# A change to a kernel

A Trainium2 kernel in Tile. Each change is traced through the code before it is run; then its result is given, and at the end why.

## The inputs

From the reference program:

~~~python
D_MODEL = 1024
BATCH = 1
SEQ = 512
DEPTH = 1
EPS = 1e-6
A_GROUPS = 8
A_GROUP_DIM = D_MODEL // A_GROUPS
A_WIDTH = A_GROUPS * A_GROUP_DIM
CHUNK = 128
B_HEADS = 8
B_HEAD_DIM = D_MODEL // 16
B_V_DIM = 2 * B_HEAD_DIM
QK_WIDTH = B_HEADS * 2 * B_HEAD_DIM
B_WIDTH = B_HEADS * B_V_DIM
Q_BLOCK = 128
IN_COLS = 2 * A_WIDTH + 2 * QK_WIDTH + B_WIDTH
N_GROUPS = 4
EXPERTS_PER_GROUP = 8
N_EXPERTS = N_GROUPS * EXPERTS_PER_GROUP
TOP_K = 2
D_EXPERT = D_MODEL // 4
MOE_BLOCK = 128
CHUNK_2 = 64
SB_BLOCK = 128
DN_HEADS = 4
DN_DK = 128
DN_DV = 128
DN_CONV = 4
SB_HEADS = 8
SB_DH = 64
DN_WIDTH = DN_HEADS * DN_DV
SB_WIDTH = SB_HEADS * SB_DH
N_BRANCH = 2
A_QKV1 = 2 * DN_HEADS * DN_DK + DN_WIDTH
A_Z1 = A_QKV1 + DN_WIDTH
A_B1 = A_Z1 + DN_HEADS
A_A1 = A_B1 + DN_HEADS
B_QKV1 = A_A1 + 3 * SB_WIDTH
B_Z1 = B_QKV1 + SB_WIDTH
G1 = B_Z1 + N_BRANCH * D_MODEL
PROJ_WIDTH = G1
_drawn_inputs = setup_inputs
def setup_inputs(seed=0):
    out = dict(first_inputs(seed))
    for name, value in second_inputs(seed + 1).items():
        if name != "x":
            out[name + "_2"] = value
    return out
def setup_inputs(seed=0):
    import zlib
    import numpy as np
    out = dict(_drawn_inputs(seed))
    spreads = {}
    factors = {'v_norm_g': 3.841,
     'b_s': 3.051,
     'q_norm_g': 4.395,
     'k_norm_g': 2.943,
     'lambda_k1': 5.281,
     'lambda_q2': 5.657,
     'sub_norm_g': 4.047,
     'b_gate': 3.865,
     'b_rg': 6.009,
     'b_re': 4.889,
     'norm_gain_2': 5.877,
     'b_gate_2': 8.0,
     'dn_out_gain_2': 8.0,
     'sb_q_gain_2': 8.0,
     'sb_k_gain_2': 8.0}
    for name, (base, spread) in spreads.items():
        noise = np.random.default_rng([zlib.crc32(name.encode()), seed]).standard_normal(out[name].shape)
        drawn = base * np.exp(spread * noise) if base else spread * noise
        out[name] = __import__('jax').numpy.asarray(drawn.astype(out[name].dtype))
    for name, factor in factors.items():
        out[name] = (out[name] * factor).astype(out[name].dtype)
    return out
~~~

## The kernel

This version passes the check below. Parts that the changes do not touch are left out, as marked.

~~~python
import math
from contextlib import ExitStack, contextmanager, nullcontext
import concourse.bass as bass
import concourse.tile as tile
from concourse import mybir
from concourse._compat import with_exitstack
from concourse.masks import make_identity
F = mybir.dt.float32
R = mybir.dt.float32r
I32 = mybir.dt.int32
BF = mybir.dt.bfloat16
AF = mybir.ActivationFunctionType
OP = mybir.AluOpType
AX = mybir.AxisListType
PSUM = bass.MemoryType.PSUM
P = 128
# ... lines 17 to 23 left out
    K.tc.cur_priority = value
    yield
    K.tc.cur_priority = old
def rsqrt_newton(K, out, src, scale, n, tag, eng=None):
# ... lines 28 to 32 left out
    nc.vector.tensor_scalar(v, src, scale, EPS, op0=OP.mult, op1=OP.add)
    ti = t.bitcast(I32)
    nc.vector.tensor_scalar(ti, v.bitcast(I32), 1, None, op0=OP.logical_shift_right)
    nc.vector.tensor_scalar(y.bitcast(I32), ti, -1.0, float(0x5F3759DF), op0=OP.mult, op1=OP.add)
    for it in range(3):
        eng.tensor_mul(t, y, y)
        eng.tensor_mul(t, t, v)
        eng.tensor_scalar(t, t, -0.5, 1.5, op0=OP.mult, op1=OP.add)
        eng.tensor_mul(out if it == 2 else y, t, y)
def split_scaled(K, H, L, src, gain):
    K.nc.scalar.activation(H, src, AF.Copy, scale=gain)
    K.nc.vector.scalar_tensor_tensor(L, src, gain, H.bitcast(F), op0=OP.mult, op1=OP.subtract)
def split_plain(K, H, L, src):
    K.nc.scalar.copy(H, src)
    return K.nc.vector.tensor_sub(L, src, H.bitcast(F))
def load_w(K, W, n0, width, nk, name, hook=None):
    parts = []
    for q in range(0, nk, 4):
        raw = K.wp.tile([P, 4, width], F, name=f"raw_{name}_{q}", tag="raw", bufs=K.nraw)
        K.nc.sync.dma_start(raw, W[q * P:(q + 4) * P, n0:n0 + width].rearrange("(c p) n -> p c n", p=P))
# ... lines 53 to 56 left out
def dense(K, xs, W, n0, nk, evac, name, stationary="x", width=512, hook=None):
    nc = K.nc
    raws = load_w(K, W, n0, width, nk, name, hook)
    acc = [K.psd.tile([P, 512], F, name=f"acc_{name}_{t}", tag="acc") for t in range(4)]
    for k in range(0, nk, 2):
        wH = K.wp.tile([P, 2, width], R, name=f"wH_{name}_{k}", tag="wH", bufs=K.nwh)
        wL = K.wp.tile([P, 2, width], R, name=f"wL_{name}_{k}", tag="wL", bufs=K.nwh)
        split_plain(K, wH, wL, raws[k // 4][:, k % 4:k % 4 + 2])
        for kk in range(2):
            d = k + kk
            H, L = xs(d)
            for t in range(4):
                ts = slice(t * P, t * P + P)
                s, e = d == 0, d == nk - 1
                if stationary == "x":
                    nc.tensor.matmul(acc[t][:, :width], H[:, ts], wH[:, kk], start=s, stop=False)
                    nc.tensor.matmul(acc[t][:, :width], H[:, ts], wL[:, kk], start=False, stop=False)
                    nc.tensor.matmul(acc[t][:, :width], L[:, ts], wH[:, kk], start=False, stop=e)
                else:
                    nc.tensor.matmul(acc[t], wH[:, kk, ts], H, start=s, stop=False)
                    nc.tensor.matmul(acc[t], wH[:, kk, ts], L, start=False, stop=False)
                    nc.tensor.matmul(acc[t], wL[:, kk, ts], H, start=False, stop=e)
    for t in range(4):
        evac(t, acc[t])
def transpose_x(K, x, rcol, gcol, hs, name):
    nc = K.nc
    src = [K.t8.tile([P, 4, 512], F, name=f"xn_{name}{n}", tag="t8") for n in range(2)]
# ... lines 84 to 86 left out
    for d in range(8):
# ... lines 88 to 90 left out
        H, L = hs(d)
        split_scaled(K, H, L, ps, gcol[:, d:d + 1])
def row_rms(K, src, out, name):
    nc = K.nc
    ss = K.sm.tile([P, 4, 2], F, name=f"ss_{name}", tag="ss")
    for t in range(4):
        for half in range(2):
            junk = K.sp.tile([P, 512], F, name=f"junk_{name}_{half}_{t}", tag="junk", bufs=2)
            nc.scalar.activation(junk, src[half][:, t], AF.Square, accum_out=ss[:, t, half:half + 1])
# ... lines 100 to 112 left out
        K.c_off[key] = (cols, off)
# ... lines 114 to 117 left out
def consts_early(K, I):
    K.ident = K.cp.tile([P, P], F, name="ident")
    make_identity(K.nc, K.ident)
    K.c_off = {}
# ... lines 122 to 124 left out
    K.cc = colf
    const_cols(K, I, "a", [("g1", I["norm1_g"][0].rearrange("(c p) -> c p", p=P))], K.nc.scalar)
def consts(K, I):
# ... lines 128 to 130 left out
    const_cols(K, I, "b", [
        ("gq", I["q_norm_g"]), ("gk", I["k_norm_g"]), ("gsub", I["sub_norm_g"]), ("gv", I["v_norm_g"][0]),
        ("bg", seg("b_gate")), ("g2", seg("norm2_g")), ("g3", seg("norm_gain_2")), ("bg2", seg("b_gate_2")),
        ("gdn", I["dn_out_gain_2"]), ("cw", I["conv_w_2"][0].rearrange("k (c p) -> (k c) p", p=P)),
        ("gsq", I["sb_q_gain_2"]), ("gsk", I["sb_k_gain_2"])], nc.sync)
    for key, n, f in (("gq", 1, 0.125), ("gsq", 1, 0.125), ("gsub", 1, 0.8), ("gdn", 1, 0.5), ("bg", 16, 0.5),
                      ("bg2", 16, 0.5)):
        nc.vector.tensor_scalar_mul(K.cc(key, 0, n), K.cc(key, 0, n), f)
def alibi(K):
    nc = K.nc
    base_i = K.sp.tile([P, 512], I32, name="base_i", tag="junk", bufs=2)
# ... lines 142 to 147 left out
def neg_lambda(K, I):
    nc = K.nc
    lamv = K.sp.tile([P, 4, 64], F, name="lamv", tag="junk", bufs=2)
    for j, nm in enumerate(("lambda_q1", "lambda_k1", "lambda_q2", "lambda_k2")):
# ... lines 152 to 155 left out
    nc.vector.tensor_reduce(ls, lp, axis=AX.X, op=OP.add)
    nc.scalar.activation(ls, ls, AF.Exp)
    nlam = K.sm.tile([P, 1], F, name="nlam")
    nc.vector.scalar_tensor_tensor(nlam, ls[:, 1:2], -0.2, ls[:, 0:1], op0=OP.add, op1=OP.subtract)
    return nlam
def first_attention(K, I, hs, filler):
# ... lines 162 to 164 left out
    def load_half(hh):
        tok = {}
        ssq = {}
        for nm, n0 in (("q", 2048), ("k", 3072)):
            T = K.t8.tile([P, 4, 512], F, name=f"{nm}tok{hh}", tag="t8")
            ss = K.sm.tile([P, 4, 8], F, name=f"ss{nm}{hh}")
            def ev(t, acc, T=T, ss=ss, nm=nm):
                nc.scalar.copy(T[:, t], acc)
                junk = K.sp.tile([P, 512], F, name=f"jk{nm}{hh}{t}", tag="junk", bufs=2)
                nc.scalar.activation(junk, acc, AF.Square)
                nc.vector.tensor_reduce(ss[:, t], junk.rearrange("p (g d) -> p g d", d=64), axis=AX.X, op=OP.add)
            dense(K, hs, w_in, n0 + 512 * hh, 8, ev, f"{nm}{hh}")
# ... lines 177 to 185 left out
        V = K.t8.tile([P, 4, 512], F, name=f"vtok{hh}", tag="t8")
        def evv(t, acc):
            if t % 2:
                nc.scalar.copy(V[:, t], acc)
            else:
                nc.vector.tensor_copy(V[:, t], acc)
        dense(K, hs, w_in, 4096 + 512 * hh, 8, evv, f"v{hh}")
        return tok["q"], tok["k"], V
    def scores(hh, j, Q, Kt):
# ... lines 195 to 197 left out
        for i, (src, g) in enumerate(((Q, "gq"), (Kt, "gk"))):
# ... lines 199 to 201 left out
            split_scaled(K, qk[:, 2 * i], qk[:, 2 * i + 1], ps, K.cc(g))
        bias = K.sp.tile([P, 512], F, name=f"bias{h}", tag="bias", bufs=2)
        nc.vector.tensor_scalar_mul(bias, base, 2.0 ** -(h + 1))
# ... lines 205 to 208 left out
        for b in range(4):
            Ln = P * (b + 1)
            for c in range(2):
# ... lines 212 to 214 left out
                nc.tensor.matmul(ps[:, :Ln], qk[rs, 0, bs], qk[rs, 2, :Ln], start=True, stop=False)
                nc.tensor.matmul(ps[:, :Ln], qk[rs, 0, bs], qk[rs, 3, :Ln], start=False, stop=False)
                nc.tensor.matmul(ps[:, :Ln], qk[rs, 1, bs], qk[rs, 2, :Ln], start=False, stop=True)
                nc.vector.tensor_tensor_reduce(
                    out=s[:, c, offs[b]:offs[b] + Ln], in0=ps[:, :Ln], in1=bias[:, 512 - Ln:],
                    op0=OP.add, op1=OP.max, scale=1.0, scalar=-3.0e38, accum_out=mx[:, b, c:c + 1])
        nc.vector.tensor_scalar_mul(mx, mx, -1.0)
        for b in range(4):
            for c in range(2):
                sl = s[:, c, offs[b]:offs[b] + P * (b + 1)]
                nc.scalar.activation(sl, sl, AF.Exp, bias=mx[:, b, c:c + 1], accum_out=sums[:, c, b:b + 1])
# ... lines 226 to 228 left out
        nc.vector.scalar_tensor_tensor(coef, sums[:, 0], K.nlam, rec[:, 1], op0=OP.mult, op1=OP.mult)
        return h, cs, s, rec, coef, offs
    def mix(st, V, O):
        h, cs, s, rec, coef, offs = st
        pso = K.psb.tile([P, 4, P], F, name=f"pso{h}", tag="ob", bufs=1)
        for b in range(4):
            sl = slice(offs[b], offs[b] + P * (b + 1))
            nc.vector.scalar_tensor_tensor(s[:, 0, sl], s[:, 1, sl], coef[:, b:b + 1], s[:, 0, sl],
                                           op0=OP.mult, op1=OP.add)
# ... lines 238 to 241 left out
            if b % 2:
                nc.scalar.copy(aT[:, :b + 1], pst[:, :b + 1])
# ... lines 244 to 248 left out
    def finish(hh, O):
        ss = K.sm.tile([P, 4, 4], F, name=f"sso{hh}")
        for t in range(4):
            junk = K.sp.tile([P, 512], F, name=f"jo{hh}{t}", tag="jo", bufs=1)
            nc.scalar.activation(junk, O[:, t], AF.Square)
            nc.vector.tensor_reduce(ss[:, t], junk.rearrange("p (g d) -> p g d", d=P), axis=AX.X, op=OP.add)
# ... lines 255 to 259 left out
    def yb_half(hh, O):
        H = K.t8.tile([P, 4, 512], R, name=f"ybH{hh}", tag="t8")
        L = K.t8.tile([P, 4, 512], R, name=f"ybL{hh}", tag="t8")
        for j in range(4):
# ... lines 264 to 266 left out
            split_scaled(K, H[:, j], L[:, j], ps, K.cc("gsub"))
        return H, L
    halves = []
    tok = load_half(0)
    for hh in range(2):
# ... lines 272 to 274 left out
        if True:
            O = K.t8.tile([P, 4, 512], F, name=f"otok{hh}", tag="t8")
# ... lines 277 to 284 left out
        K.tc.cur_priority = p0 + 20000
        tok = nxt
    return halves, nxt
def gate_values(K, I, hs):
    nc = K.nc
    Vs = []
    for n in range(2):
        V = K.t8.tile([P, 4, 512], F, name=f"va{n}", tag="t8")
        ss = K.sm.tile([P, 4, 4], F, name=f"ssva{n}")
        def ev(t, acc):
            nc.scalar.copy(V[:, t], acc)
            junk = K.sp.tile([P, 512], F, name=f"jva{n}{t}", tag="junk", bufs=2)
            nc.scalar.activation(junk, acc, AF.Square)
            nc.vector.tensor_reduce(ss[:, t], junk.rearrange("p (g d) -> p g d", d=P), axis=AX.X, op=OP.add)
        dense(K, hs, I["w_in"][0], 1024 + 512 * n, 8, ev, f"va{n}")
# ... lines 300 to 306 left out
def gating(K, I, hs, Vs):
# ... lines 308 to 312 left out
    for q in range(2):
# ... lines 314 to 316 left out
        nc.scalar.copy(wsT[:, 4 * q:4 * q + 4], ps)
# ... lines 318 to 320 left out
    for n in range(2):
        z = K.sp.tile([P, 4, 512], F, name=f"z{n}", tag="s", bufs=2)
        for gg in range(4):
# ... lines 324 to 327 left out
            nc.vector.scalar_tensor_tensor(
                z[:, gg].rearrange("p (t s) -> p t s", s=P), ps, K.cc("gv", g),
                wb[:, 1, g:g + 1].to_broadcast((P, 4, P)), op0=OP.mult, op1=OP.add)
        H = K.t8.tile([P, 4, 512], R, name=f"yaH{n}", tag="t8")
        L = K.t8.tile([P, 4, 512], R, name=f"yaL{n}", tag="t8")
        def evu(t, acc):
            nc.vector.tensor_mul(z[:, t], acc, z[:, t])
            split_plain(K, H[:, t], L[:, t], z[:, t])
        dense(K, hs, I["w_in"][0], 512 * n, 8, evu, f"u{n}", stationary="w")
        ya.append((H, L))
    return ya
def gate_unit(K, hs, Wg, g0, bkey, n, br, pool, tag):
    nc = K.nc
    g = pool.tile([P, 4, 512], F, name=f"g_{bkey}{br}{n}", tag=tag)
    def evg(t, acc):
        with after(K):
            nc.scalar.activation(g[:, t], acc, AF.Tanh, bias=K.cc(bkey, 8 * br + 4 * n + t), scale=0.5)
        nc.vector.tensor_scalar(g[:, t], g[:, t], 0.5, 0.5, op0=OP.mult, op1=OP.add)
    dense(K, hs, Wg, g0 + 1024 * br + 512 * n, 8, evg, f"g{bkey}{br}{n}", stationary="w")
    return g
def up_unit(K, ys, Wu, nk, g, m, bkey, n, br):
    nc = K.nc
    def evu(t, acc):
        if br == 0:
# ... lines 352 to 355 left out
    dense(K, ys, Wu, 512 * n, nk, evu, f"up{bkey}{br}{n}", stationary="w")
def split_merged(K, ms, bkey):
    out = []
    for n in range(2):
        H = K.t8.tile([P, 4, 512], R, name=f"mH_{bkey}{n}", tag="t8")
        L = K.t8.tile([P, 4, 512], R, name=f"mL_{bkey}{n}", tag="t8")
        for t in range(0, 4, 2):
            split_plain(K, H[:, t:t + 2], L[:, t:t + 2], ms[n][:, t:t + 2])
        out.append((H, L))
# ... lines 365 to 367 left out
def first_block(K, I, dbg):
# ... lines 369 to 371 left out
    for half in range(2):
        t = K.t8.tile([P, 4, 512], F, name=f"x{half}", tag="t8")
# ... lines 374 to 377 left out
    K.alibi = alibi(K)
# ... lines 379 to 381 left out
    for half in range(2):
        h.append((K.t8.tile([P, 4, 512], R, name=f"hH{half}", tag="t8"),
                  K.t8.tile([P, 4, 512], R, name=f"hL{half}", tag="t8")))
    hs = sel(h)
    transpose_x(K, xs, r, K.cc("g1", 0, 8), hs, "h1")
    yb, Vs = first_attention(K, I, hs, lambda: gate_values(K, I, hs))
    consts2(K)
    router_consts(K)
    ya = gating(K, I, hs, Vs)
    ms = []
    for n in range(2):
        m = K.sp.tile([P, 4, 512], F, name=f"m1{n}", tag="s", bufs=2)
        for br, (ys, Wu) in enumerate(((ya, "w_up_a"), (yb, "w_up_b"))):
            g = gate_unit(K, hs, I["w_gate"][0], 0, "bg", n, br, K.t8r, "t8r")
            up_unit(K, sel(ys), I[Wu][0], 8, g, m, "bg", n, br)
# ... lines 397 to 399 left out
def out_and_logits(K, I, m, xr):
# ... lines 401 to 404 left out
    nc.vector.tensor_mul(wr, wr, bcast3(K.cc("g2", 0, 8), 36))
    K.br = K.cp.tile([P, 36], F, name="br")
    nc.scalar.dma_start(K.br[:, 0:4], I["b_rg"].to_broadcast((P, 4)))
    nc.scalar.dma_start(K.br[:, 4:36], I["b_re"].to_broadcast((P, 32)))
    gg = K.t8r.tile([P, 2, 1024], F, name="g2b", tag="t8r")
    K.g2b = gg[:, 0]
    nc.scalar.dma_start(K.g2b, I["norm2_g"].to_broadcast((P, 1024)))
    G2 = K.t8r.tile([P, 2, 1024], F, name="G2", tag="t8r")
    K.Gs = [G2[:, 0], G2[:, 1], gg[:, 1]]
    for G in K.Gs:
        nc.gpsimd.memset(G, 0.0)
    K.h2d = K.dp.tile([512, 1024], F, name="x1d")
    K.ss2 = K.sm.tile([P, 4, 2], F, name="ss_n2")
    K.pre = {}
    def prefetch(e):
        K.pre[e] = moe_weights(K, I, e)
    x1, K.lgh = [], []
    for n in range(2):
        xo = K.t8.tile([P, 4, 512], F, name=f"x1_{n}", tag="t8")
        nc.gpsimd.dma_start(xo, xr[:, :, 512 * n:512 * n + 512])
        if m is not None:
            def ev(t, acc):
                nc.vector.tensor_add(xo[:, t], acc, xo[:, t])
            dense(K, sel(m), I["w_out"][0], 512 * n, 8, ev, f"o1{n}", hook=lambda: prefetch(0) if n else None)
# ... lines 429 to 433 left out
        for d in range(4):
# ... lines 435 to 437 left out
            if d % 2:
                nc.scalar.copy(xT[:, d], ps)
            else:
                nc.vector.tensor_copy(xT[:, d], ps)
        for t in range(4):
            junk = K.sp.tile([P, 512], F, name=f"jn2{n}{t}", tag="jo", bufs=1)
            nc.scalar.activation(junk, xo[:, t], AF.Square, accum_out=K.ss2[:, t, n:n + 1])
# ... lines 445 to 459 left out
        K.lgh = lgh
# ... lines 461 to 463 left out
def router_consts(K):
    nc, V = K.nc, K.nc.vector
    it = K.sp.tile([P, 2, P], I32, name="it", tag="junk", bufs=2)
# ... lines 467 to 469 left out
    K.slot = K.cp.tile([P, P], F, name="slot")
    V.tensor_copy(K.slot, it[:, 0])
    K.pj = K.cp.tile([P, 9], F, name="pj")
    V.tensor_copy(K.pj, it[:, 1, 0:9])
    pf = K.pj[:, 0:1]
    K.mh = K.cp.tile([P, 2], F, name="mh")
    V.tensor_scalar(K.mh[:, 0:1], pf, 64.0, None, op0=OP.is_lt)
    V.tensor_scalar(K.mh[:, 1:2], pf, 64.0, None, op0=OP.is_ge)
    K.Cb = K.cp.tile([P, 4, 16, 7], BF, name="Cb")
# ... lines 479 to 481 left out
    K.ustr = K.cp.tile([P, 2, P], BF, name="ustr")
    V.tensor_sub(K.ustr[:, 0], K.uinc, K.ident)
    V.tensor_copy(K.ustr[:, 1], K.ones)
    K.JJ = K.cp.tile([P, 64], F, name="JJ")
    V.tensor_add(K.JJ, K.ident[:, 0:64], K.ident[:, 64:128])
def router(K):
# ... lines 488 to 503 left out
    V = nc.vector
# ... lines 505 to 508 left out
    V.tensor_add(lg, lg, bc(K.br.unsqueeze(1), (4, 36)))
# ... lines 510 to 512 left out
        V.tensor_reduce(mx, src, axis=AX.X, op=OP.max)
        V.tensor_tensor(oh, src, bc(mx.unsqueeze(3), (4, g, n)), op=OP.is_equal)
        V.tensor_mul(oh, oh, bc(jf[:, :n].unsqueeze(1).unsqueeze(1), (4, g, n)))
        V.tensor_reduce(fi, oh, axis=AX.X, op=OP.min)
        V.tensor_tensor(oh, oh, bc(fi.unsqueeze(3), (4, g, n)), op=OP.is_equal)
# ... lines 518 to 523 left out
    V.scalar_tensor_tensor(le2, oh1, NEG, le, op0=OP.mult, op1=OP.add)
# ... lines 525 to 542 left out
    K.posm = K.cp.tile([P, 4, 32], F, name="posm")
    big = tmp(4, 32)
    V.tensor_scalar(big.rearrange("p t e -> p (t e)"), Mv, -1.0e6, 1.0e6, op0=OP.mult, op1=OP.add)
# ... lines 546 to 553 left out
    K.gi = K.cp.tile([P, 16], I32, name="gi")
    K.ti = K.cp.tile([P, 16], I32, name="ti")
    K.rs = K.cp.tile([P, 16], F, name="rslot")
    for k0, nk in ((0, 2), (2, 14)):
        psd = K.psb.tile([P, nk, 7], F, name=f"psdisp{k0}", tag="b", bufs=3)
# ... lines 559 to 570 left out
    K.mxi = K.cp.tile([P, 1], I32, name="mxi")
# ... lines 572 to 574 left out
    nc.scalar.activation(eg, eg, AF.Exp)
    gate = tmp(4)
    V.tensor_reduce(gate, eg, axis=AX.X, op=OP.add)
# ... lines 578 to 581 left out
    V.tensor_reduce(e2, d12, axis=AX.X, op=OP.add)
    nc.scalar.activation(e2, e2, AF.Exp)
# ... lines 584 to 586 left out
    K.cw = K.cp.tile([P, 2, 4], F, name="cw")
    V.tensor_mul(K.cw[:, 0], gate, den)
    V.tensor_mul(K.cw[:, 1], K.cw[:, 0], e2)
def slot_index(K, sb, gi, ti, rs, nk, nm):
    V = K.nc.vector
    f = K.sm.tile([P, 2, nk], F, name=f"sidx{nm}")
    V.scalar_tensor_tensor(f[:, 0], sb[:, :, 1], 128.0, sb[:, :, 0], op0=OP.mult, op1=OP.add)
    V.tensor_scalar(f[:, 0], f[:, 0], 1.0, 4096.0, op0=OP.mult, op1=OP.add)
# ... lines 595 to 597 left out
    V.tensor_scalar(f[:, 1], sb[:, :, 2], K.mh[:, 0:1], None, op0=OP.mult)
    V.scalar_tensor_tensor(f[:, 1], sb[:, :, 3], K.mh[:, 1:2], f[:, 1], op0=OP.mult, op1=OP.add)
    V.scalar_tensor_tensor(f[:, 1], f[:, 0], 2.0, f[:, 1], op0=OP.mult, op1=OP.add)
    V.tensor_copy(ti, f[:, 1])
def moe_weights(K, I, e, dyn=False):
# ... lines 603 to 606 left out
        nm = "d"
# ... lines 608 to 610 left out
        nm = str(e)
    w13 = []
    for q in range(2):
        t = K.t8.tile([P, 4, 512], F, name=f"w13_{nm}_{q}", tag="t8")
# ... lines 615 to 619 left out
        w2 = K.wp.tile([P, 2, 1024], F, name=f"w2_{nm}", tag="raw", bufs=K.nraw)
    else:
        w2 = K.t8.tile([P, 2, 1024], F, name=f"w2_{nm}", tag="t8")
# ... lines 623 to 625 left out
    K.nc.gpsimd.indirect_dma_start(out=G, out_offset=None, in_=K.h2d[:, :],
                                   in_offset=bass.IndirectOffsetOnAxis(ap=idx, axis=0),
                                   bounds_check=511, oob_is_err=False)
def scatter_rows(K, Y, idx):
    K.nc.gpsimd.indirect_dma_start(out=K.yd[:, :], out_offset=bass.IndirectOffsetOnAxis(ap=idx, axis=0),
                                   in_=Y, in_offset=None, bounds_check=1023, oob_is_err=False)
def pack_rows(K, G, rs, nm):
    nc = K.nc
    nc.vector.scalar_tensor_tensor(G, G, rs, K.g2b, op0=OP.mult, op1=OP.mult)
    S = K.sp.tile([P, 8, 2, 2, 64], R, name=f"S{nm}", tag="s", bufs=2)
    for q in range(2):
# ... lines 637 to 639 left out
        H, L = S[:, 4 * q:4 * q + 4, :, 0], S[:, 4 * q:4 * q + 4, :, 1]
        nc.scalar.copy(H, ps)
        nc.vector.tensor_sub(L, ps, H.bitcast(F))
    return S
def expert_in(K, S, js, w13, nm, mid=None):
    nc = K.nc
    acc = [K.psd.tile([P, 512], F, name=f"acc_e{nm}{j}", tag="acc") for j in js]
    for k in range(0, 8, 2):
        wH = K.wp.tile([P, 2, 512], R, name=f"ewH{nm}_{k}", tag="wH", bufs=K.nwh)
        wL = K.wp.tile([P, 2, 512], R, name=f"ewL{nm}_{k}", tag="wL", bufs=K.nwh)
        spl = split_plain(K, wH, wL, w13[k // 4][:, k % 4:k % 4 + 2])
# ... lines 651 to 656 left out
        K.last_in = mm
        if mid is not None and k == 2:
            with K.tc.issue_after(spl.ins), K.tc.issue_after(mm.ins):
                mid()
    out = []
    for a, j in zip(acc, js):
        pre = K.sp.tile([P, 512], F, name=f"pre{nm}{j}", tag="bias", bufs=2)
        nc.scalar.copy(pre, a)
# ... lines 665 to 667 left out
        th = K.sp.tile([P, 2, 64], F, name=f"th{nm}{j}", tag="th", bufs=2)
        nc.scalar.activation(th, pm[:, 0:2], AF.Tanh, scale=0.5)
        hid = K.sp.tile([P, 2, 64], F, name=f"hid{nm}{j}", tag="hid", bufs=2)
        nc.vector.scalar_tensor_tensor(th, th, 1.0, pm[:, 0:2], op0=OP.add, op1=OP.mult)
        nc.vector.scalar_tensor_tensor(hid, th, 0.5, pm[:, 2:4], op0=OP.mult, op1=OP.mult)
        out.append(hid)
    return out
def expert_out(K, po, j, hid, w2):
    for n in range(2):
        for f in range(2):
            K.nc.tensor.matmul(po[n][64 * j:64 * j + 64], hid[:, f], w2[:, f, 512 * n:512 * n + 512],
                               start=(f == 0), stop=(f == 1), tile_position=(0, 64 * j))
def moe(K, I, x1):
# ... lines 681 to 685 left out
    K.yd = K.dp.tile([1024, 1024], F, name="yd")
    def finish(po, Y, idx):
        nc.scalar.copy(Y[:, 0:512], po[0])
        nc.vector.tensor_copy(Y[:, 512:1024], po[1])
        scatter_rows(K, Y, idx)
    def out_tiles(nm):
        po = [K.psd.tile([P, 512], F, name=f"po{nm}_{n}", tag="acc") for n in range(2)]
        Y = K.sp.tile([P, 1024], F, name=f"Y{nm}", tag="aT", bufs=2)
        return po, Y
# ... lines 695 to 702 left out
    for k in range(16):
# ... lines 704 to 710 left out
        po, Y = out_tiles(str(k))
        with tc.issue_after(K.last_in.ins) if k == 15 else nullcontext():
            for j in range(2):
                expert_out(K, po, j, hid[j], ws[j])
        finish(po, Y, K.ti[:, k:k + 1])
    x2 = []
    for n in range(2):
        xo = K.t8.tile([P, 4, 512], F, name=f"x2_{n}", tag="t8")
# ... lines 719 to 722 left out
    for t in range(4):
        y = K.t8.tile([P, 2, 1024], F, name=f"yl{t}", tag="t8")
        nc.sync.dma_start(y, yv[t])
        for n in range(2):
            for i in range(2):
                nc.vector.scalar_tensor_tensor(x2[n][:, t], y[:, i, 512 * n:512 * n + 512], K.cw[:, i, t:t + 1],
                                               x2[n][:, t], op0=OP.mult, op1=OP.add)
    return x2
def overflow(K, I, G, out_tiles, finish):
# ... lines 732 to 738 left out
    with tc.If(rv > 64):
# ... lines 740 to 742 left out
        with tc.For_i(0, 4) as r:
            with tc.For_i(0, 32) as e:
                pe = K.sp.tile([P, 4, 2], F, name="pe", tag="ovp", bufs=1)
                nc.sync.dma_start(pe, pd[bass.ds(e, 1)].rearrange("o p t i -> (o p) t i"))
                nc.vector.tensor_scalar(pe[:, :, 0], pe[:, :, 0], roff, None, op0=OP.add)
# ... lines 748 to 765 left out
                S = pack_rows(K, G, rs, "ov")
                w13, w2 = moe_weights(K, I, e, dyn=True)
                hid = expert_in(K, S, [0, 1], w13, "ov")
                po, Y = out_tiles("ov")
                for j in range(2):
                    expert_out(K, po, j, hid[j], w2)
                finish(po, Y, ti)
            nc.vector.tensor_scalar(roff, roff, -128.0, None, op0=OP.add)
def consts2(K):
    nc = K.nc
    c = K.cp
    K.ones = c.tile([P, P], F, name="ones")
    nc.gpsimd.memset(K.ones, 1.0)
    K.uinc = c.tile([P, P], F, name="uinc")
    nc.gpsimd.affine_select(out=K.uinc, in_=K.ones, pattern=[[1, P]], base=0, channel_multiplier=-1,
                            compare_op=OP.is_ge, fill=0.0)
    up = K.sp.tile([P, P], F, name="upper", tag="junk", bufs=2)
    nc.vector.tensor_sub(up, K.uinc, K.ident)
    K.lmask = c.tile([P, 8, P], F, name="lmask")
# ... lines 785 to 788 left out
    xf = K.sp.tile([P, P], F, name="xf", tag="bias", bufs=2)
    nc.vector.tensor_copy(xf, xi[:, 0])
    for lb in range(7):
        nc.vector.scalar_tensor_tensor(K.lmask[:, lb], xf, float(2 ** lb), up, op0=OP.is_ge, op1=OP.mult)
# ... lines 793 to 797 left out
    K.ntri = c.tile([P, 2, P], R, name="ntri")
    low = K.sp.tile([P, 2, P], F, name="low", tag="junk", bufs=2)
    nc.vector.tensor_scalar(low[:, 0], K.uinc, 1.0, -1.0, op0=OP.mult, op1=OP.add)
    nc.vector.tensor_scalar(low[:, 1], K.ones, -1.0, None, op0=OP.mult)
# ... lines 802 to 804 left out
def delta_inputs(K, I, hs, W):
# ... lines 806 to 808 left out
    for ti, nm in enumerate(("k", "q", "v")):
# ... lines 810 to 812 left out
        T = K.t8.tile([P, 4, 512], F, name=f"tok2{nm}", tag="t8")
        def ev(h, acc, nm=nm, U=U, T=T, col0=col0, ti=ti):
            j0 = col0 // P + h
            y = K.sp.tile([P, 512], F, name=f"cv{nm}{h}", tag="cv", bufs=2)
            th = K.sp.tile([P, 512], F, name=f"cth{nm}{h}", tag="cth", bufs=2)
            nc.scalar.activation(y, acc, AF.Copy, scale=K.cc("cw", 36 + j0))
            nc.vector.tensor_copy(U[:, h, 3:515], acc)
            for j in range(3):
                nc.vector.scalar_tensor_tensor(y, U[:, h, j:j + 512], K.cc("cw", 12 * j + j0), y, op0=OP.mult, op1=OP.add)
            nc.scalar.activation(th, y, AF.Tanh, scale=0.5)
            nc.vector.scalar_tensor_tensor(y, th, 1.0, y, op0=OP.add, op1=OP.mult)
# ... lines 824 to 827 left out
            if nm == "v":
                nc.scalar.activation(dst, ps, AF.Copy, scale=0.5)
            else:
                nc.scalar.copy(dst, ps)
                nc.scalar.activation(th.rearrange("p (t d) -> p t d", d=P), ps, AF.Square)
                nc.vector.tensor_reduce(ss[:, ti, :, h], th.rearrange("p (t d) -> p t d", d=P), axis=AX.X, op=OP.add)
        dense(K, hs, W, col0, 8, ev, f"a{nm}", stationary="w")
# ... lines 835 to 840 left out
def delta_gates(K, I, BA):
# ... lines 842 to 846 left out
    nc.scalar.activation(beta, BA[:, :, 0:4], AF.Tanh, scale=0.5)
    nc.vector.tensor_scalar(beta, beta, 0.5, 0.5, op0=OP.mult, op1=OP.add)
    nc.scalar.activation(al[:, 0], al[:, 0], AF.Exp)
# ... lines 850 to 853 left out
    nc.scalar.activation(l, l, AF.Exp, scale=-1.0)
    nc.scalar.activation(l, l, AF.Ln, bias=1.0)
    g = K.sm.tile([P, 4, 4], F, name="gdel")
    nc.vector.scalar_tensor_tensor(g, a, 0.0, l, op0=OP.max, op1=OP.add)
    nc.vector.scalar_tensor_tensor(g, g, -1.0, al[:, 0:1].to_broadcast((P, 4, 4)), op0=OP.mult, op1=OP.mult)
# ... lines 859 to 867 left out
    nc.scalar.activation(ex, ex, AF.Exp)
    be = K.sm.tile([P, 16], F, name="bexp")
    nc.vector.tensor_mul(be, beta.rearrange("p t h -> p (t h)"), ex[:, 0])
    return beta.rearrange("p t h -> p (t h)"), g, gc, ex, be
def delta_prep(K, t, tok, r, dg, qT, kqT):
    nc = K.nc
    beta, g, gc, ex, be = dg
# ... lines 875 to 882 left out
    for src, dst in ((kn, kT), (qn, qT[:, t])):
# ... lines 884 to 886 left out
        nc.scalar.copy(dst, ps)
    kbe = K.sp.tile([P, 4, P], F, name=f"kbe{t}", tag="kbe", bufs=2)
# ... lines 889 to 897 left out
    nc.scalar.activation(DL, DL, AF.Exp, scale=-1.0)
    nc.scalar.activation(DU, DU, AF.Exp)
# ... lines 900 to 911 left out
    for h in range(4):
        nc.scalar.activation(X[:, h], pk[:, h], AF.Copy, scale=beta[:, 4 * t + h:4 * t + h + 1])
# ... lines 914 to 918 left out
    nc.scalar.copy(MT, pm)
# ... lines 920 to 927 left out
def delta_level(K, st, lb):
# ... lines 929 to 935 left out
    nc.scalar.copy(X, px)
# ... lines 937 to 943 left out
        nc.vector.tensor_sub(T, T, p2)
    nc.vector.tensor_sub(Tt, Tt, p1)
def delta_apply(K, st, wT):
    nc = K.nc
    t = st["t"]
    Tt, vn, kbe = st["W5"][:, 2], st["vn"], st["kbe"]
    pu = K.psb.tile([P, 4, P], F, name=f"psu{t}", tag="b", bufs=3)
    for h in range(4):
        nc.tensor.matmul(pu[:, h], Tt[:, h], vn[:, h], start=True, stop=True)
    nc.scalar.copy(vn, pu)
    pw = K.psb.tile([P, 4, P], F, name=f"psw{t}", tag="b", bufs=3)
    for h in range(4):
        nc.tensor.matmul(pw[:, h], kbe[:, h], Tt[:, h], start=True, stop=True)
    nc.scalar.copy(wT[:, t], pw)
    nc.vector.tensor_mul(st["kn"], st["kn"], bcast3(st["ekd"], P))
def delta_scan(K, tok, dg, qT, wT, kqT, O):
    nc = K.nc
    ex = dg[3]
    S = None
    for t in range(4):
        u = tok["v"][:, t].rearrange("p (h d) -> p h d", d=P)
        kd = tok["k"][:, t].rearrange("p (h d) -> p h d", d=P)
        Ot = O[:, t].rearrange("p (h d) -> p h d", d=P)
        if t:
            pw = K.psb.tile([P, 4, P], F, name=f"psws{t}", tag="b", bufs=3)
            for h in range(4):
                nc.tensor.matmul(pw[:, h], wT[:, t, h], S[:, h], start=True, stop=True)
            nc.vector.tensor_sub(u, u, pw)
            pq = K.psb.tile([P, 4, P], F, name=f"psqs{t}", tag="b", bufs=3)
            for h in range(4):
                nc.tensor.matmul(pq[:, h], qT[:, t, h], S[:, h], start=True, stop=True)
            for h in range(4):
                nc.scalar.activation(Ot[:, h], pq[:, h], AF.Copy, scale=ex[:, 0, 4 * t + h:4 * t + h + 1])
        po = K.psb.tile([P, 4, P], F, name=f"pso2{t}", tag="b", bufs=3)
        for h in range(4):
            nc.tensor.matmul(po[:, h], kqT[:, t, h], u[:, h], start=True, stop=True)
        if t:
            nc.vector.tensor_add(Ot, Ot, po)
        else:
            nc.scalar.copy(Ot, po)
        if t < 3:
            pS = K.psb.tile([P, 4, P], F, name=f"psS{t}", tag="b", bufs=3)
            for h in range(4):
                nc.tensor.matmul(pS[:, h], kd[:, h], u[:, h], start=True, stop=True)
            Sn = K.sp.tile([P, 4, P], F, name=f"S2{t}", tag="kT", bufs=2)
            if t:
                for h in range(4):
                    nc.vector.scalar_tensor_tensor(Sn[:, h], S[:, h], ex[:, 1, 4 * t + h:4 * t + h + 1], pS[:, h],
                                                   op0=OP.mult, op1=OP.add)
            else:
                nc.vector.tensor_copy(Sn, pS)
            S = Sn
def after(K):
    return K.tc.issue_after(K.act_mark.ins) if K.act_mark is not None else nullcontext()
OFFS = [0, 512, 896, 1152]
def stick_qk(K, c2, Q, Kt):
    nc = K.nc
    qk = K.t8r.tile([P, 4, 512], R, name=f"qkbT{c2}", tag="t8r")
    for i, (src, gk) in enumerate(((Q, "gsq"), (Kt, "gsk"))):
        ps = K.psb.tile([P, 512], F, name=f"psqkb{c2}_{i}", tag="b", bufs=3)
        for t in range(4):
            nc.tensor.transpose(ps[:, t * P:t * P + P], src[:, t, c2 * P:c2 * P + P], K.ident)
        split_scaled(K, qk[:, 2 * i], qk[:, 2 * i + 1], ps, K.cc(gk))
    return qk
def stick_keep(K, h, qk):
    nc = K.nc
    hh = h % 2
    rs = slice(64 * hh, 64 * hh + 64)
    HL = K.sp.tile([P, 2, 1280], R, name=f"spHL{h}", tag="s", bufs=2)
    LS = K.sp.tile([P, 1280], F, name=f"LS{h}", tag="kbe", bufs=2)
    for kb in range(4):
        n = 512 - P * kb
        o = slice(OFFS[kb], OFFS[kb] + n)
        ks, qs = slice(kb * P, kb * P + P), slice(kb * P, 512)
        pz = K.psb.tile([P, 512], F, name=f"psz{h}_{kb}", tag="b", bufs=3)
        z = pz[:, :n]
        nc.tensor.matmul(z, qk[rs, 2, ks], qk[rs, 0, qs], start=True, stop=False)
        nc.tensor.matmul(z, qk[rs, 2, ks], qk[rs, 1, qs], start=False, stop=False)
        nc.tensor.matmul(z, qk[rs, 3, ks], qk[rs, 0, qs], start=False, stop=True)
        l = K.sp.tile([P, 512], F, name=f"l{h}_{kb}", tag=("cv", "junk")[kb % 2], bufs=2)[:, :n]
# ... lines 1024 to 1034 stand in the diff
                                compare_op=OP.is_gt, fill=0.0)
        split_plain(K, HL[:, 0, o], HL[:, 1, o], sp)
    return HL, LS
def stick_mix(K, h, st, po, V):
    nc = K.nc
    HL, LS = st
    hh = h % 2
    for kb in range(4):
        n = 512 - P * kb
        o = slice(OFFS[kb], OFFS[kb] + n)
        pr = K.psb.tile([P, 512], F, name=f"psr{h}_{kb}", tag="b", bufs=3)
        for i in range(2):
            nc.tensor.matmul(pr[:, :n], K.ntri[:, 0], HL[:, i, o], start=(i == 0), stop=(i == 1 and kb == 3))
        for k2 in range(kb + 1, 4):
            n2 = 512 - P * k2
            for i in range(2):
# ... lines 1051 to 1063 stand in the diff
        cur = st
        if h < 7:
            c = (h + 1) // 2
            if c not in qks:
                qks[c] = stick_qk(K, c, Q, Kt)
            st = stick_keep(K, h + 1, qks[c])
        if h % 2 == 0:
# ... lines 1071 to 1077 stand in the diff
    r3 = K.sm.tile([P, 4], F, name="r3")
    row_rms(K, x2, r3, "n3")
    for n in range(2):
        nc.sync.dma_start(x2d.rearrange("(t p) d -> p t d", p=P)[:, :, 512 * n:512 * n + 512], x2[n])
    h = []
    for half in range(2):
        h.append((K.t8.tile([P, 4, 512], R, name=f"h3H{half}", tag="t8"),
                  K.t8.tile([P, 4, 512], R, name=f"h3L{half}", tag="t8")))
    hs = sel(h)
    transpose_x(K, x2, r3, K.cc("g3", 0, 8), hs, "h3")
    tok, r = delta_inputs(K, I, hs, W)
    BA = K.sm.tile([P, 4, 8], F, name="BA")
    bt = {}
    ssb = K.sm.tile([P, 2, 4, 8], F, name="ssb")
    def sq(i, t, src):
        junk = K.sp.tile([P, 512], F, name=f"jb{i}{t}", tag="junk", bufs=2)
        nc.scalar.activation(junk, src, AF.Square)
        nc.vector.tensor_reduce(ssb[:, i, t], junk.rearrange("p (g d) -> p g d", d=64), axis=AX.X, op=OP.add)
    Q = K.t8.tile([P, 4, 512], F, name="qbtok", tag="t8")
    def evA(t, acc):
        nc.vector.tensor_copy(BA[:, t], acc[:, 0:8])
        nc.scalar.copy(Q[:, t, 0:252], acc[:, 8:260])
    def evB(t, acc):
        nc.scalar.copy(Q[:, t, 252:512], acc[:, 0:260])
        sq(0, t, Q[:, t])
    dense(K, hs, W, 2048, 8, evA, "qbA", width=260)
    dg = delta_gates(K, I, BA)
    dense(K, hs, W, 2308, 8, evB, "qbB", width=260)
    qT = K.t8.tile([P, 4, 4, P], F, name="qT2", tag="t8")
    wT, kqT = (K.t8r.tile([P, 4, 4, P], F, name=nm, tag="t8r") for nm in ("wT2", "kqT2"))
    p0 = K.tc.cur_priority
    K.tc.cur_priority = p0 + 10000
    Kt = K.t8.tile([P, 4, 512], F, name="kbtok", tag="t8")
    def evK(t, acc):
        nc.scalar.copy(Kt[:, t], acc)
        sq(1, t, acc)
    dense(K, hs, W, 2568, 8, evK, "kb")
    V = K.t8.tile([P, 4, 512], F, name="vbtok", tag="t8")
    dense(K, hs, W, 3080, 8, lambda t, acc: nc.scalar.copy(V[:, t], acc), "vb")
    rb = K.sm.tile([P, 2, 32], F, name="rb2")
    rsqrt_newton(K, rb.rearrange("p a b -> p (a b)"), ssb.rearrange("p a t h -> p (a t h)"), 1.0 / 64, 64, "b2")
    for i, T in enumerate((Q, Kt)):
        for t in range(4):
            v = T[:, t].rearrange("p (g d) -> p g d", d=64)
            nc.vector.tensor_mul(v, v, bcast3(rb[:, i, 8 * t:8 * t + 8], 64))
    def raw_unit(n0, nm):
        Z = K.t8.tile([P, 4, 512], F, name=nm, tag="t8")
        def ev(t, acc):
            if t % 2:
                nc.scalar.copy(Z[:, t], acc)
            else:
# ... lines 1129 to 1140 stand in the diff
            for lb in range(1, 7):
                for st in a:
                    delta_level(K, st, lb)
            for st in a:
                delta_apply(K, st, wT)
        O = tok["q"]
        delta_scan(K, tok, dg, qT, wT, kqT, O)
        sso = K.sm.tile([P, 16], F, name="sso2")
        for t in range(4):
            junk = K.sp.tile([P, 512], F, name=f"jo2{t}", tag="kT", bufs=2)
            nc.scalar.activation(junk, O[:, t], AF.Square)
            nc.vector.tensor_reduce(sso[:, 4 * t:4 * t + 4], junk.rearrange("p (g d) -> p g d", d=P), axis=AX.X, op=OP.add)
        ro = K.sm.tile([P, 16], F, name="ro2")
        rsqrt_newton(K, ro, sso, 1.0 / P, 16, "o2")
        for t in range(4):
            v = O[:, t].rearrange("p (g d) -> p g d", d=P)
            nc.vector.tensor_mul(v, v, bcast3(ro[:, 4 * t:4 * t + 4], P))
        for hd in range(4):
            ps = K.psb.tile([P, 512], F, name=f"psoa{hd}", tag="b", bufs=3)
            for t in range(4):
                nc.tensor.transpose(ps[:, t * P:t * P + P], O[:, t, hd * P:hd * P + P], K.ident)
# ... lines 1162 to 1200 stand in the diff
    out = []
    for n in range(2):
        xo = K.t8.tile([P, 4, 512], F, name=f"xo{n}", tag="t8")
        nc.gpsimd.dma_start(xo, x2d.rearrange("(t p) d -> p t d", p=P)[:, :, 512 * n:512 * n + 512])
        def ev(t, acc):
            nc.vector.tensor_add(xo[:, t], acc, xo[:, t])
        dense(K, sel(m), I["w_out_2"][0], 512 * n, 8, ev, f"o2{n}")
        out.append(xo)
    return out
@with_exitstack
def body(ctx: ExitStack, tc, I, O, dbg=None):
    K = Ctx()
    K.tc, K.nc = tc, tc.nc
    nc = tc.nc
    K.nraw, K.nwh = 2, 2
    K.act_mark = None
    K.cp = ctx.enter_context(tc.tile_pool(name="cp", bufs=1))
    K.wp = ctx.enter_context(tc.tile_pool(name="wp", bufs=2))
    K.t8 = ctx.enter_context(tc.tile_pool(name="t8", bufs=12))
    K.t8r = ctx.enter_context(tc.tile_pool(name="t8r", bufs=2))
    K.psd = ctx.enter_context(tc.tile_pool(name="psd", bufs=4, space=PSUM))
    K.psb = ctx.enter_context(tc.tile_pool(name="psb", bufs=3, space=PSUM))
    K.dp = ctx.enter_context(tc.tile_pool(name="dp", bufs=1, space=bass.MemoryType.DRAM))
    def tok(ap):
        return ap.rearrange("(t p) d -> p t d", p=P)
    def load(name):
        xs = []
        for n in range(2):
            xo = K.t8.tile([P, 4, 512], F, name=f"ld{n}", tag="t8")
            nc.sync.dma_start(xo, tok(I[name])[:, :, 512 * n:512 * n + 512])
            xs.append(xo)
        return xs
    def store(dst, x):
        for n in range(2):
            nc.sync.dma_start(tok(dst)[:, :, 512 * n:512 * n + 512], x[n])
    with ExitStack() as s1:
        K.sm = s1.enter_context(tc.tile_pool(name="sm", bufs=1))
        K.sp = s1.enter_context(tc.tile_pool(name="sp", bufs=2))
        if dbg in ("x2", "b2"):
            consts_early(K, I)
            consts(K, I)
            consts2(K)
            router_consts(K)
            x = load("xin") if dbg == "b2" else out_and_logits(K, I, None, tok(I["xin"]))
        else:
            x = first_block(K, I, dbg)
        if dbg not in ("x1", "b2"):
            x = moe(K, I, x)
    if dbg in ("x1", "x2"):
        store(O, x)
        return
    K.sm = ctx.enter_context(tc.tile_pool(name="sm2", bufs=1))
    K.sp = ctx.enter_context(tc.tile_pool(name="sp2", bufs=2))
    x2d = K.dp.tile([512, 1024], F, name="x2d")
    x = second_block(K, I, x, x2d)
    store(O, x)
_INS = ["x", "norm1_g", "w_in", "v_norm_g", "w_s", "b_s", "q_norm_g", "k_norm_g", "lambda_q1", "lambda_k1",
        "lambda_q2", "lambda_k2", "sub_norm_g", "w_up_a", "w_up_b", "w_gate", "b_gate", "w_out", "norm2_g",
        "w_rg", "b_rg", "w_re", "b_re", "w1", "w3", "w2", "norm_gain_2", "w_in_2", "b_gate_2", "conv_w_2",
        "a_log_2", "dt_bias_2", "dn_out_gain_2", "sb_q_gain_2", "sb_k_gain_2", "w_up_a_2", "w_up_b_2", "w_out_2"]
def kernel(**inputs):
    import numpy as np
    import concourse.bacc as bacc
    from concourse.bass_utils import run_bass_kernel_spmd
    nc = bacc.Bacc("TRN2", target_bir_lowering=False, num_devices=1)
    arrays, aps = {}, {}
    for name in _INS:
        a = np.ascontiguousarray(inputs[name])
        arrays[f"in_{name}"] = a
        aps[name] = nc.dram_tensor(f"in_{name}", a.shape, mybir.dt.from_np(a.dtype), kind="ExternalInput").ap()
    out = nc.dram_tensor("out_0", (1, 512, 1024), F, kind="ExternalOutput").ap()
    with tile.TileContext(nc) as tc:
        body(tc, aps, out[0])
    r = run_bass_kernel_spmd(nc, [arrays], core_ids=[0])
    return np.asarray(r.results[0]["out_0"]).reshape(1, 512, 1024)
~~~

## The check

Each version is built for the chip and then run in the instruction-level simulator with its race detector on. The run must end, and the outputs must be finite and agree with the reference within bounds. A version can fail by a data race, a semaphore race, a deadlock, NaN or inf, wrong values, a read of memory that it has not written, or a refusal by the build. The simulator fills memory that was never written with NaN and refuses most reads of bytes that still belong to an earlier tile. Tile gives a tile its slot at its first write; tiles of one tag take their slots in the order in which the code first writes them, while other ready work may be reordered; a deadlock over slots is found when the kernel is built.

## Change 1, to the kernel above

~~~diff
--- before.py
+++ after.py
@@ -1024,11 +1024,11 @@
         sp = K.sp.tile([P, 512], F, name=f"sp{h}_{kb}", tag=("cth", "kT")[kb % 2], bufs=2)[:, :n]
         ab = nc.scalar.activation(l, z, AF.Abs)
         if h == 0 and kb == 0:
-            with K.tc.issue_after(ab.ins):
+            with K.tc.issue_after(ab.ins), K.tc.issue_after(K.tanh_last.ins):
                 K.act_mark = nc.scalar.preload_act_table_set("natural_log_exp_and_others")
         with after(K):
             nc.scalar.activation(l, l, AF.Exp, scale=-1.0)
-        nc.scalar.activation(l, l, AF.Ln, bias=1.0)
+        K.ln_last = nc.scalar.activation(l, l, AF.Ln, bias=1.0)
         nc.vector.scalar_tensor_tensor(sp, z, 0.0, l, op0=OP.max, op1=OP.add)
         nc.vector.scalar_tensor_tensor(LS[:, o], z, 0.0, l, op0=OP.min, op1=OP.subtract)
         nc.gpsimd.affine_select(out=sp[:, :P], in_=sp[:, :P], pattern=[[1, P]], base=0, channel_multiplier=-1,
@@ -1051,13 +1051,13 @@
                 nc.tensor.matmul(pr[:, n - n2:n], K.ntri[:, 1], HL[:, i, OFFS[k2]:OFFS[k2] + n2],
                                  start=False, stop=(k2 == 3 and i == 1))
         nc.vector.tensor_add(LS[:, o], LS[:, o], pr[:, :n])
-        K.act_last = nc.scalar.activation(LS[:, o], LS[:, o], AF.Exp)
+        nc.scalar.activation(LS[:, o], LS[:, o], AF.Exp)
         dg = LS[:, OFFS[kb]:OFFS[kb] + P]
         nc.gpsimd.affine_select(out=dg, in_=dg, pattern=[[1, P]], base=0, channel_multiplier=-1,
                                 compare_op=OP.is_gt, fill=0.0)
         nc.tensor.matmul(po[64 * hh:64 * hh + 64, P * kb:512], V[:, kb, h * 64:h * 64 + 64], LS[:, o],
                          start=(kb == 0), stop=(kb == 3), tile_position=(0, 64 * hh))
-def stick(K, Q, Kt, V, ob):
+def stick(K, Q, Kt, V, zb):
     qks = {0: stick_qk(K, 0, Q, Kt)}
     st = stick_keep(K, 0, qks[0])
     for h in range(8):
@@ -1071,7 +1071,7 @@
             po = K.psb.tile([P, 512], F, name=f"psob{h}", tag="ob", bufs=1)
         stick_mix(K, h, cur, po, V)
         if h % 2:
-            K.nc.scalar.copy(ob[:, h // 2], po)
+            K.nc.vector.scalar_tensor_tensor(zb[:, h // 2], po, 0.5, zb[:, h // 2], op0=OP.mult, op1=OP.mult)
 def second_block(K, I, x2, x2d):
     nc = K.nc
     W = I["w_in_2"][0]
@@ -1129,12 +1129,13 @@
                 nc.vector.tensor_copy(Z[:, t], acc)
         dense(K, hs, W, n0, 8, ev, nm, stationary="w")
         return Z
-    za = K.t8.tile([P, 4, 512], F, name="za", tag="t8")
-    def evz(t, acc):
-        th = K.sp.tile([P, 512], F, name=f"tha{t}", tag="junk", bufs=2)
-        nc.scalar.activation(th, acc, AF.Tanh, scale=0.5)
-        nc.vector.scalar_tensor_tensor(za[:, t], th, 1.0, acc, op0=OP.add, op1=OP.mult)
-    dense(K, hs, W, 1536, 8, evz, "za", stationary="w")
+    za, zb = (K.t8.tile([P, 4, 512], F, name=nm, tag="t8") for nm in ("za", "zb"))
+    for z, n0, nm in ((za, 1536, "za"), (zb, 3592, "zb")):
+        def evz(t, acc):
+            th = K.sp.tile([P, 512], F, name=f"t{nm}{t}", tag="junk", bufs=2)
+            K.tanh_last = nc.scalar.activation(th, acc, AF.Tanh, scale=0.5)
+            nc.vector.scalar_tensor_tensor(z[:, t], th, 1.0, acc, op0=OP.add, op1=OP.mult)
+        dense(K, hs, W, n0, 8, evz, nm, stationary="w")
     with prio(K, p0):
         for t in range(0, 4, 2):
             a = [delta_prep(K, u, tok, r, dg, qT, kqT) for u in (t, t + 1)]
@@ -1162,39 +1163,27 @@
             nc.vector.scalar_tensor_tensor(za[:, hd], ps, K.cc("gdn"), za[:, hd], op0=OP.mult, op1=OP.mult)
     K.tc.cur_priority = p0 + 20000
     with prio(K, p0 + 30000):
-        zb = raw_unit(3592, "zb")
-        gates = {(0, br): raw_unit(4104 + 1024 * br, f"gr{br}") for br in range(2)}
-    ob = K.t8.tile([P, 4, 512], F, name="ob", tag="t8")
-    stick(K, Q, Kt, V, ob)
+        gates = {(n, br): raw_unit(4104 + 1024 * br + 512 * n, f"gr{n}{br}") for n, br in ((0, 0), (0, 1), (1, 0))}
+    stick(K, Q, Kt, V, zb)
     K.tc.cur_priority = p0 + 40000
-    K.act_mark = K.act_last
-    def silu2(z, t):
-        th = K.sp.tile([P, 512], F, name=f"thz{t}", tag="junk", bufs=2)
-        with after(K):
-            nc.scalar.activation(th, z[:, t], AF.Tanh, scale=0.5)
-        nc.vector.scalar_tensor_tensor(z[:, t], th, 1.0, z[:, t], op0=OP.add, op1=OP.mult)
-    for c2 in range(4):
-        silu2(zb, c2)
-        nc.vector.scalar_tensor_tensor(zb[:, c2], ob[:, c2], 0.5, zb[:, c2], op0=OP.mult, op1=OP.mult)
-    for br in range(2):
-        g = gates[0, br]
+    K.act_mark = K.ln_last
+    for (n, br), g in gates.items():
         for t in range(4):
             with after(K):
-                nc.scalar.activation(g[:, t], g[:, t], AF.Tanh, bias=K.cc("bg2", 8 * br + t), scale=0.5)
+                nc.scalar.activation(g[:, t], g[:, t], AF.Tanh, bias=K.cc("bg2", 8 * br + 4 * n + t), scale=0.5)
             nc.vector.tensor_scalar(g[:, t], g[:, t], 0.5, 0.5, op0=OP.mult, op1=OP.add)
+    gates[1, 1] = gate_unit(K, hs, W, 4104, "bg2", 1, 1, K.t8, "t8")
     ys = []
     for nm, z in (("oa", za), ("ob", zb)):
         H = K.t8.tile([P, 4, 512], R, name=f"{nm}H", tag="t8")
         L = K.t8.tile([P, 4, 512], R, name=f"{nm}L", tag="t8")
-        for t in range(0, 4, 2):
-            split_plain(K, H[:, t:t + 2], L[:, t:t + 2], z[:, t:t + 2])
+        for t in range(4):
+            split_plain(K, H[:, t], L[:, t], z[:, t])
         ys.append((H, L))
     ms = []
     for n in range(2):
         m = K.sp.tile([P, 4, 512], F, name=f"m2{n}", tag="s", bufs=2)
         for br in range(2):
-            if (n, br) not in gates:
-                gates[n, br] = gate_unit(K, hs, W, 4104, "bg2", n, br, K.t8, "t8")
             up_unit(K, sel([ys[br]]), I[("w_up_a_2", "w_up_b_2")[br]][0], 4, gates[n, br], m, "bg2", n, br)
         ms.append(m)
     m = split_merged(K, ms, "bg2")
~~~

### Trace

1. The hunks in order.
- `stick_keep`: the table preload is also placed after `K.tanh_last`, and each Ln is stored as `K.ln_last`.
- `stick_mix`: the Exp result is no longer stored as `K.act_last`.
- `stick`: the last parameter becomes `zb`. The PSUM tile `psob` (tag `ob`) is now read by a VectorE multiply into `zb[:, h // 2]`.
- `za` section: `za` and `zb` (both tag `t8`) are each filled by a dense whose evacuation does Tanh and a multiply, before the `prio(K, p0)` block.
- After the scan: three raw gates instead of `zb` plus two. The tile `ob` is gone, `K.act_mark = K.ln_last`, `silu2` is gone, the Tanh bias index gains `4 * n`, gate (1,1) is built early, and splits are done per `t`.

2. Preload order. `K.tanh_last` is rebound on each evacuation. After both denses it is the Tanh of zb with t=3. The first stick Abs comes later in trace order, so the name exists. The edge runs from the Tanh to the preload on ScalarE. Nothing in zb's dense depends on stick, so no cycle is visible here.

3. `K.ln_last`. Its final binding is h=7, kb=3. Gate Tanhs are queued behind it. Exps of `stick_mix(7)` may land among them. The Trainium skill, in its ScalarE activation LUT page, says the back end puts a load before every activation that needs one, and `exp_and_others` holds both exp and tanh. Only time is at stake.

4. Arithmetic and columns. A_A1 = 1536+512+4+4 = 2056. B_QKV1 = 3592 and B_Z1 = 4104. So `zb` from 3592 reads the right 512 columns and the gates start at 4104. Key (1,0) gives 4104+512 and bias 4·1+t, and (0,1) gives 5128 and 8+t. These match `gate_unit`'s `g0 + 1024 * br + 512 * n` and `8 * br + 4 * n + t`. The old chain was zb·(tanh+1), then ob·0.5·zb. The new one is po·0.5·zb with zb already activated, so the values are equal.

5. Closure check. `evz` refers to `z`, and `dense` calls `evac` inside the same loop trip, so trip 1 writes za and trip 2 writes zb. The junk tiles have 2 slots and each is read by the next VectorE instruction. The late-binding suspicion closes.

6. Operand legality. The new multiply has `in0=po` in PSUM and `in1=zb` in SBUF, with fp32 output to SBUF. That is one PSUM tensor input, and the PSUM page of the Trainium skill allows VectorE at most one. Rows 0–127 of po are written by both heads' matmuls. The operands are fine.

7. Slots of tag `t8`, 12 in number. Who holds them at the point where zb is first written? In code order of first writes:
- h3H0, h3L0, h3H1, h3L1: 4 (read by every `hs` dense up to gate (1,1)).
- tok2k, tok2q, tok2v: 7 (`delta_scan` reads k and v and writes O = `tok["q"]`).
- qbtok: 8.
- kbtok: 9.
- vbtok: 10.
- za: 11.
- zb: 12.
The x2 pair is released once it has been stored to `x2d` and normalised into the xn pair. The xn pair ends with `transpose_x`.

8. Where does `qT` stand? `qT = K.t8.tile([P, 4, 4, P], ..., tag="t8")` is called before Kt, but a slot is given at the first write. That write is in `delta_prep`, through `(qn, qT[:, t])` and `copy(dst, ps)`, under `with prio(K, p0)` after both denses. So qT is the next first write after zb, the 13th live tile. Before the change the order was 10 tiles, za 11, qT 12, and it fitted exactly. The old zb was first written after the scan block, when qT, k and v could leave.

9. Can the lower priority value p0 let qT go first? zb is written at p0+10000, and qT at p0, but first writes within one tag keep the code's order. qT therefore cannot take the slot ahead of zb. Priority only reorders other ready work.

10. Can any of the 12 leave before qT is written?
- h tiles: read by `raw_unit(...)` for the gates and by `gate_unit(K, hs, W, 4104, ...)`. The gate tiles are themselves `t8` tiles first written after qT, so these reads come behind it.
- tok k, q, v: `delta_scan` multiplies `qT[:, t, h]` for t≥1, updates u and reads kd. These end only after qT exists.
- za: read by the `K.cc("gdn")` multiply on transposed O, after the scan, and by the split later.
- zb: read in `stick` and then by the split.

11. The remaining hope is Q, Kt and V. Could stick run ahead and free them? `stick_qk` writes `qkbT` in tag `t8r`, whose `bufs=2`. kqT2 and wT2 are first written in the delta block, earlier in code, and hold both slots. kqT2 is read in `delta_scan` by `kqT[:, t, h]` and wT2 by `wT[:, t, h]`, so qkbT waits for the scan, and the scan waits for qT. Q and Kt are read by all four `stick_qk` calls, and V by `stick_mix`, which needs `stick_keep` on qk. None can be released first.

12. Do left-out lines matter? The middle of `delta_inputs` shows U in no printed pool. If U were in `t8` it would only add to the count or be released before. In `delta_prep` the destination tuple with `qT[:, t]` and the `copy(dst, ps)` into it are printed, whatever its left-out lines hold. The count of 13 rests on printed lines.

13. Later places, briefly. After the scan the live tiles would be h 4, Q, Kt, V, za, zb and three gates, which is 12. After stick Q, Kt and V leave, making room for gate (1,1) and the oa pair; h then leaves for the ob pair. That part would fit.

14. Weighing. The cycle is: qT waits for a `t8` slot, every holder waits on the scan or on something behind qT, and the scan waits for qT. It holds on every schedule and is met while the slots are assigned at build time. Values, legality and activation order show no fault. The forecast is a slot deadlock reported at build.

Verdict before the run: it deadlocks (chance of passing: 4 in 100).

### Result

The version deadlocked.

~~~text
DeadlockException: Deadlock detected!
Tile kbe2_8908 (needed by I-8909, InstTensorTensor from kernel.py::889) is waiting for a slot of tag 'kbe' of pool 'sp2' (bufs=2); all of that tag's slots are held by kbe0_8548, kbe1_8607.
Tile qT2_7974 (needed by I-8547, InstTensorCopy from kernel.py::887) is waiting for a slot of tag 't8' of pool 't8' (bufs=12); all of that tag's slots are held by h3H0_7023, h3H1_7025, h3L0_7024, h3L1_7026, kbtok_7977, qbtok_7682, tok2k_7096, tok2q_7287, tok2v_7478, vbtok_8114, za_8266, zb_8267.
Tile acc_gr01_0_9538 (needed by I-9546, InstMatmult from kernel.py::76) is waiting for a slot of tag 'acc' of pool 'psd' (bufs=4); all of that tag's slots are held by acc_gr00_0_9413, acc_gr00_1_9414, acc_gr00_2_9415, acc_gr00_3_9416.
Tile wH_gr01_4_9598 (needed by I-9600, InstTensorCopy from kernel.py::46) is waiting for a slot of tag 'wH' of pool 'wp' (bufs=2); all of that tag's slots are held by wH_gr01_0_9542, wH_gr01_2_9570.
Tile raw_gr10_4_9661 (needed by I-9662, InstDMACopy from kernel.py::52) is waiting for a slot of tag 'raw' of pool 'wp' (bufs=2); all of that tag's slots are held by raw_gr01_4_9536, raw_gr10_0_9659.
If the tiles on a line above must be live at the same time, raise bufs= for their tag or give some of them another tag.
  line 1261, in kernel: with tile.TileContext(nc) as tc:
~~~

## Trying a fix

Steps 7 to 11 found it: qT2 is the thirteenth tile for `bufs=12` of t8, whose holders the message names with zb among them. The kbe, acc, wH and raw lines are further waits. A repair must write zb only after the scan releases slots, still before stick's preload.

~~~diff
--- before.py
+++ after.py
@@ -1130,6 +1130,6 @@
         dense(K, hs, W, n0, 8, ev, nm, stationary="w")
         return Z
-    za, zb = (K.t8.tile([P, 4, 512], F, name=nm, tag="t8") for nm in ("za", "zb"))
-    for z, n0, nm in ((za, 1536, "za"), (zb, 3592, "zb")):
+    def silu_unit(n0, nm):
+        z = K.t8.tile([P, 4, 512], F, name=nm, tag="t8")
         def evz(t, acc):
             th = K.sp.tile([P, 512], F, name=f"t{nm}{t}", tag="junk", bufs=2)
@@ -1137,4 +1137,6 @@
             nc.vector.scalar_tensor_tensor(z[:, t], th, 1.0, acc, op0=OP.add, op1=OP.mult)
         dense(K, hs, W, n0, 8, evz, nm, stationary="w")
+        return z
+    za = silu_unit(1536, "za")
     with prio(K, p0):
         for t in range(0, 4, 2):
@@ -1163,4 +1165,5 @@
             nc.vector.scalar_tensor_tensor(za[:, hd], ps, K.cc("gdn"), za[:, hd], op0=OP.mult, op1=OP.mult)
     K.tc.cur_priority = p0 + 20000
+    zb = silu_unit(3592, "zb")
     with prio(K, p0 + 30000):
         gates = {(n, br): raw_unit(4104 + 1024 * br + 512 * n, f"gr{n}{br}") for n, br in ((0, 0), (0, 1), (1, 0))}
~~~

At the first write of `qT` only eleven other t8 tiles are live. After the scan, tok k, q, v and `qT` leave; h, Q, Kt, V, za and zb make nine, and three gates make exactly twelve. After stick, Q, Kt and V make room for gate (1,1) and the oa pair, and h leaves for the ob pair. The preload still follows zb's last Tanh. The main risk is a fault in the later half, which no run has reached. Chance of passing: 86 in 100.

The patched version passed the check.

The pass confirms that `qT` gets the twelfth `t8` slot and that the later sequence fits; the patched version was not run on a chip. The patch cures the fault. It gives up the early evacuation of zb: its first write now comes behind that of `qT` and waits until a holder frees a `t8` slot. The matmuls of zb's dense write `acc` tiles of `psd` and need not wait for that. "A repair must write zb only after the scan" is too narrow: the message itself offers a larger `bufs=` or another tag, though no run shows that either fits in SBUF.

## Why change 1 failed

The deciding rule is the stated one that tiles of one tag take their slots in code order of first writes. Where the slots do not suffice for both, a tile that is needed only late must therefore not be first written ahead of one on which the release of slots depends. Before the change, `zb = raw_unit(3592, "zb")` stood behind the scan block in the code, so `qT` came first, whatever the priorities were.

On a chip. The build stops while the instructions are being ordered, so no program exists and nothing reaches a chip.

The trace in hindsight. The forecast was right. Step 8 decided it, with steps 7, 10 and 11 for the holders, none of which can leave.

Step 10 gives too strong a reason for the h tiles in "so these reads come behind it". The message shows the four `acc` slots held by gr00, so matmuls of that unit read h before `qT` is written. Only the evacuation into its gate tile waits for `qT`. The matmuls of gr01 wait for those `acc` slots, so the h tiles still cannot leave.

Step 13 is imprecise, though its conclusion that the later part fits holds: "After the scan the live tiles would be h 4, Q, Kt, V, za, zb and three gates, which is 12" omits `tok2q`. `O = tok["q"]` is read by the transposes that feed the `gdn` multiply into `za`, so right after the scan the three gates would bring the count to 13, and the last of them waits. The count is 12 only after those transposes. The count in the try, which lets tok q leave with the scan, has the same gap. The patched version has the same later sequence and passed.

Step 12 leaves the pool of U open, since its lines are left out; the message's list of `t8` holders has no U tile, so U takes none of the twelve slots at that point.

To carry over. When a change moves the first write of a long-lived tile ahead of another tile of the same tag, count the live holders at that other tile's first write, and check for each holder whether its last reader depends on the tile still waiting.
